# A change to a kernel

A Trainium2 kernel in raw Bass for eight cores. Each change is traced through the code before it is run; then its result is given, and at the end why.

## The inputs

From the reference program:

~~~python
D_MODEL = 1024
BATCH = 8
SEQ = 4096
DEPTH = 1
MLA_HEADS = 8
MLA_NOPE_DIM = 64
MLA_ROPE_DIM = 32
MLA_V_DIM = 64
MLA_Q_RANK = 384
MLA_KV_RANK = 256
MLA_QK_DIM = MLA_NOPE_DIM + MLA_ROPE_DIM
RET_HEADS = 4
RET_QK_DIM = 64
RET_V_DIM = 128
CHUNK = 128
Q_BLOCK = 128
MLA_WIDTH = MLA_HEADS * MLA_V_DIM
RET_WIDTH = RET_HEADS * RET_V_DIM
D_MIX = MLA_WIDTH + RET_WIDTH
IN_SPLITS = (MLA_Q_RANK, MLA_KV_RANK, MLA_ROPE_DIM,
             RET_HEADS * RET_QK_DIM, RET_HEADS * RET_QK_DIM, RET_WIDTH, RET_WIDTH)
IN_COLS = sum(IN_SPLITS)
D_FF = ((8 * D_MODEL + 3 * 256 - 1) // (3 * 256)) * 256
ROPE_BASE = 10000.0
EPS = 1e-6
kernel_name = "hybrid_mla_retention_sandwich_adaln"
def setup_inputs(seed: int = 0) -> dict:
    key = jax.random.key(seed)
    ks = jax.random.split(key, 24)
    L = DEPTH
    nrm = lambda k, shape, fan_in: jax.random.normal(k, shape, jnp.float32) * fan_in ** -0.5
    gain = lambda k, n: 1.0 + 0.05 * jax.random.normal(k, (L, n), jnp.float32)
    return {
        "x": jax.random.normal(ks[0], (BATCH, SEQ, D_MODEL), jnp.float32),
        "c": jax.random.normal(ks[1], (BATCH, D_MODEL), jnp.float32),
        "positions": (jax.random.randint(ks[2], (BATCH, 1), 0, 512, jnp.int32)
                      + jnp.arange(SEQ, dtype=jnp.int32)[None, :]),
        "w_ada": 0.5 * nrm(ks[3], (L, D_MODEL, 6 * D_MODEL), D_MODEL),
        "b_ada": 0.01 * jax.random.normal(ks[4], (L, 6 * D_MODEL), jnp.float32),
        "pre_norm_mix": gain(ks[5], D_MODEL),
        "w_in": nrm(ks[6], (L, D_MODEL, IN_COLS), D_MODEL),
        "q_a_norm": gain(ks[7], MLA_Q_RANK),
        "w_q_b": nrm(ks[8], (L, MLA_Q_RANK, MLA_HEADS * MLA_QK_DIM), MLA_Q_RANK),
        "kv_a_norm": gain(ks[9], MLA_KV_RANK),
        "w_kv_b": nrm(ks[10], (L, MLA_KV_RANK, MLA_HEADS * (MLA_NOPE_DIM + MLA_V_DIM)), MLA_KV_RANK),
        "mla_out_norm": gain(ks[11], MLA_WIDTH),
        "ret_gn_gain": gain(ks[12], RET_WIDTH),
        "w_out": nrm(ks[13], (L, D_MIX, D_MODEL), D_MIX),
        "post_norm_mix": gain(ks[14], D_MODEL),
        "pre_norm_ffn": gain(ks[15], D_MODEL),
        "w_gate": nrm(ks[16], (L, D_MODEL, D_FF), D_MODEL),
        "w_up": nrm(ks[17], (L, D_MODEL, D_FF), D_MODEL),
        "w_down": nrm(ks[18], (L, D_FF, D_MODEL), D_FF),
        "post_norm_ffn": gain(ks[19], D_MODEL),
    }
~~~

## The kernel

This version passes the check below. Parts that the changes do not touch are left out, as marked.

~~~python
import contextlib
import numpy as np
import concourse.bass as bass
import concourse.mybir as mybir
from concourse.bass_utils import run_bass_kernel_spmd
F32 = mybir.dt.float32
BF16 = mybir.dt.bfloat16
I32 = mybir.dt.int32
AF = mybir.ActivationFunctionType
ALU = mybir.AluOpType
T = 4096
D = 1024
NSB = 8
DFF = 2816
NJ = 22
NZ = 2208
EPS = 1e-6
PI = float(np.pi)
SCALE = float(96 ** -0.5)
MAGIC = 12582912.0
C1 = 6.28125
C2 = 2 * PI - C1
BASE = 16512
ARENA = 212800
VROW = 4 * 8 * 66
KZ = ARENA - 8 * 8192
VZ = KZ - 8 * 2 * VROW
# ... lines 28 to 32 left out
RL = R6 + 6144
# ... lines 34 to 38 left out
GROUPS = [(0, 384), (384, 288), (672, 512), (1184, 512), (1696, 512)]
ADA = [6, 7, 8, 9, 4, 5, 10, 11]
ORDER = [6, 7, 5, 4, 3, 2, 1, 0]
LOOK = 3
FILL = 0.42
F_AT = {0: ("g", 4), 2: ("u", 4), 4: ("d", 1), 6: ("g", 5), 7: ("u", 5)}
SQ = [0, 3, 8, 13]
SQ0 = [5, 8, 11, 13]
NPT = 5
SM = {}
# ... lines 49 to 53 left out
    def __init__(self, sem):
        self.sem = sem
        self.count = 0
        self.at = {}
    def tick(self, *event, by=1):
        self.count += by
        self.at[event] = self.count
        return self.sem, by
    def land(self, *event):
        return self.tick(*event, by=16)
class Quiet:
    def __getattr__(self, name):
        return lambda *a, **k: self
class Engine:
    def __init__(self, e, counting):
        self.e = e
        self.counting = counting
        self.passed = {}
    def wait_ge(self, signal, *event):
        if self.counting:
            return
        v = signal.at[event]
        if v > self.passed.get(id(signal), 0):
            self.passed[id(signal)] = v
            self.e.wait_ge(signal.sem, v)
class Names:
    pass
def bcast(v, dims):
    return bass.AP(v.tensor, v.offset, [list(v.ap[0])] + [list(d) for d in dims])
def squares_at(sb):
    return SQ if sb else SQ0
# ... lines 85 to 95 left out
        return p[1] >= 6 and p[2] % 2 == 1
    if k == "h2":
        return p[1] == 0 and p[2] % 2 == 1
    if k == "op":
        return p[1] >= 5
    return k == "g"
class Plan:
    def __init__(self):
        self.seat = {}
        self.users = {}
        self.turn = {}
        self.slots = stage_a(self)
        self.bridge = bridge(self)
        self.before_scores = [self.users[b] for b in range(4)]
        self.before_acc = [self.users[4 + n] for n in range(2)]
        self.items, rest = stage_b(self)
        fill_banks(self, self.items)
        for b in range(4):
            self.users[b] = ("scores",)
        for b in (4, 5):
            self.users[b] = ("sums",)
        self.steps = stage_c(rest)
        step_banks(self, self.steps)
        self.score_events()
        self.follow_up()
        self.row_uses()
    def score_events(self):
        self.masks = []
        self.ends = []
        self.first_item = {}
        self.last_item = {}
        self.w_loads = {}
        left = {8 * si + h: 4 * s + 4 for si, s in enumerate(ORDER) for h in range(8)}
        for k, (si, units, now) in enumerate(self.items):
            self.first_item.setdefault(si, k)
            self.last_item[si] = k
            self.masks.append(any(kb >= 4 * ORDER[si] for u in units for h, kb, o, c0 in u))
            ends = []
            for u in units:
                for h, kb, o, c0 in u:
                    left[8 * si + h] -= 1
                    if left[8 * si + h] == 0:
                        ends.append(8 * si + h)
            self.ends.append(ends)
        for i, (key, si) in enumerate(W_AT.items()):
            self.w_loads.setdefault(self.first_item[si] + 4, []).append(key)
        k6 = self.first_item[6]
        self.x6_load = {k6 + 4: [0, 1], k6 + 12: [2], k6 + 14: [3]}
        self.x6 = {k6 + 11: 0, k6 + 13: 1, k6 + 19: 2, k6 + 21: 3}
    def follow_up(self):
        self.pool_at = {}
        self.dve_at = {}
        self.sp_at = {}
        self.row_at = {}
        for k, (si, units, now) in enumerate(self.items):
            for p in now:
                if p[0] == "op" and p[3:] == (1, 3):
                    self.pool_at.setdefault(k + 2, []).append(p)
                elif p == ("yst", 5):
                    for j in range(4):
                        self.row_at[k + j] = (5, j)
                    self.pool_at.setdefault(k + 4, []).append(p)
                elif p[0] == "yst":
                    self.pool_at.setdefault(k + 1, []).append(p)
                elif p[0] == "fin":
                    for hf in range(2):
                        self.pool_at.setdefault(k + 2 + hf, []).append(p + (hf,))
                    self.sp_at.setdefault(k + 4, []).append(p)
                elif p[0] == "qr":
                    self.pool_at.setdefault(k + 2, []).append(p)
                elif p[0] == "o":
                    n = 4 * p[1] + p[2]
                    self.pool_at.setdefault(k + 1, []).append(("state", n))
                    self.dve_at.setdefault(k + 2, []).append(n)
                    self.pool_at.setdefault(k + 3, []).append(("gated", n))
                    self.sp_at.setdefault(k + 4, []).append(("gated", n))
                if p == ("k", 3, 6):
                    for i in range(16):
                        self.sp_at.setdefault(k + 2 + 3 * i, []).append(("wo", i))
                        self.pool_at.setdefault(k + 8 + 3 * i, []).append(("wo", i))
        n = len(self.items)
        self.pool_rest = [p for k in sorted(self.pool_at) if k >= n for p in self.pool_at[k]]
        self.sp_rest = [p for k in sorted(self.sp_at) if k >= n for p in self.sp_at[k]]
    def row_uses(self):
        at = []
        for i, st in enumerate(self.steps):
            for p in st[-1]:
                if p[0] == "x2":
                    at.append((i, p))
            if st[0] == "d" and st[3] == 1:
                at.append((i, ("out", st[1], st[2])))
        self.out_done = max(st[2] for st in self.steps if st[0] == "f" and st[1] == 0 and any(p[0] == "op" for p in st[3])) + 1
        self.xf_list = [p for i, p in at]
        self.xf = {p: n for n, p in enumerate(self.xf_list)}
        self.f_loads = {}
        self.f_stores = {}
        for n, (i, p) in enumerate(at):
            start = at[n - 2][0] if n >= 2 else self.out_done
            self.f_loads.setdefault(start, []).append(p)
            if p[0] == "out":
                self.f_stores.setdefault(i, []).append(p[1:])
    def sit(self, p, banks, ring):
        i = self.turn.get(ring, 0)
        self.turn[ring] = i + 1
        b = banks[i % len(banks)]
        self.seat[p] = (b, self.users.get(b))
        self.users[b] = p
Z = (0, 1, 2, 3)
X = (4, 5)
def stage_a(P):
    slots = []
    for c2, b in enumerate((4, 5, 6, 3)):
        P.sit(("t", 0, c2), (b,), "first")
    for sb in range(NSB):
        if sb == 0:
            zs = [(j, g) for j in range(4) for g in (0, 1)] + [(j, g) for g in (2, 3, 4) for j in range(4)]
        else:
            zs = [(j, g) for j in range(4) for g in range(5)]
        pv = sb - 1
        at = {i: [] for i in range(20)}
        if sb > 0:
            at[1].append(("rk", pv))
            at[2].append(("rq", pv))
            at[3].append(("ck", pv))
            at[4].append(("cqa", pv))
            at[5] += [("v", pv, 0), ("v", pv, 1)]
            at[6] += [("v", pv, 2), ("v", pv, 3)]
            at[7].append(("cqb", pv))
# ... lines 224 to 235 left out
        else:
            for i, p in enumerate([("qr", 0, 0, 0), ("qr", 0, 0, 1), ("qn", 0, 0), ("qn", 0, 1), ("qr", 0, 1, 0), ("qr", 0, 1, 1), ("qn", 0, 2), ("qn", 0, 3)]):
                at[11 + i].append(p)
        for i, (j, g) in enumerate(zs):
# ... lines 240 to 249 left out
COST = {"k": 0.44, "qr": 0.66, "qn": 0.66, "yst": 0.1, "yt": 0.46, "yg": 0.2, "op": 0.44, "fin": 0.1, "rk": 0.46, "rq": 0.46, "ck": 0.46, "cqa": 0.46,
        "cqb": 0.46, "v": 0.44, "s": 0.3, "u": 0.24, "o": 0.46, "wo": 0.3, "h2": 0.46}
FB = (6, 7)
def bridge(P):
    lst = [("k", 0, t) for t in range(3)] + [("rk", 7), ("o", 6, 3), ("rq", 7), ("ck", 7), ("cqa", 7), ("cqb", 7)]
    lst += [("v", 7, j) for j in range(4)] + [("k", 0, t) for t in range(3, 7)]
    for p in lst:
        if p[0] == "o":
            P.sit(p, (7,), "o")
        else:
            P.sit(p, (4, 5, 6), "b")
    return lst
def out_pieces(si):
    lst = [("yst", si), ("yg", si, 0), ("yg", si, 1), ("yt", si, 0), ("yt", si, 1)]
    for j in range(4):
        for hf in range(2):
            lst += [("op", si, j, hf, q) for q in range(4)]
            if hf == 1 and j > 0:
                lst.insert(len(lst) - 2, ("fin", si, j - 1))
            if hf == 0 and j + 2 < 4:
                lst.append(("yg", si, j + 2))
            if hf == 1 and j + 2 < 4:
                lst.append(("yt", si, j + 2))
    lst.append(("fin", si, 3))
    return lst
def joined(lists):
    out = []
    for o in lists:
        if out and o and out[-1][0] == "fin" and o[0][0] == "yst":
            a = o.index(("op", o[0][1], 0, 0, 3)) + 1
            o = o[:a] + [out.pop()] + o[a:]
        k = [p[0] for p in o].index("yt") if o and o[0][0] == "yst" else 0
        if k and ("op", o[0][1] - 1, 3, 1, 0) in out:
            a = out.index(("op", o[0][1] - 1, 3, 0, 0)) if ("op", o[0][1] - 1, 3, 0, 0) in out else 0
            out[a:a] = o[:1]
            b = out.index(("op", o[0][1] - 1, 3, 1, 0))
            out[b:b] = o[1:k]
            out += o[k:]
        else:
            out += o
    return out
def woven(q, o):
    lst = []
    while o[:1] and any(p[0] == "op" and p[4] > 0 for p in o[:2 if o[0][0] == "fin" else 1]):
        lst, o = lst + o[:1], o[1:]
    lst, q = lst + q[:2], q[2:]
    while q or o:
        n = 1
        while o[:1] and o[0][0] == "op" and n < len(o) and (o[n - 1][0] == "fin" or o[n - 1][4] < 3):
            n += 1
        lst += q[:1] + o[:n]
        q, o = q[1:], o[n:]
    return lst
def q_pieces(si):
    return [("qr", si, 0, 0), ("qr", si, 0, 1), ("qn", si, 0), ("qn", si, 1), ("qr", si, 1, 0), ("qr", si, 1, 1), ("qn", si, 2), ("qn", si, 3)]
def heads_items(s):
    units = []
    for h in range(8):
        full = [[(h, kb, 0, 0)] for kb in range(4 * s)]
        if h % 2 == 0:
            k = max(0, len(full) - 6)
            full[k:k] = [[(h, 4 * s + 2, 0, 256), (h + 1, 4 * s + 2, 256, 256)]]
        units += [[(h, 4 * s, 0, 0)], [(h, 4 * s + 1, 0, 128), (h, 4 * s + 3, 384, 384)]] + full
    return [units[k:k + 2] for k in range(0, len(units), 2)]
def stage_b(P):
    items = []
    rest = []
    for si, s in enumerate(ORDER):
        its = heads_items(s)
        n = len(its)
        if si == 0:
            fill = [("k", 1, t) for t in range(7)]
            for j in range(4):
                fill += [("s", 7, j), ("u", 7, j), ("k", j, 7), ("o", 7, j)] + [("k", 2, t) for t in (2 * j, 2 * j + 1) if t < 7]
            fill += [("k", 3, t) for t in range(7)] + q_pieces(1)
            n = 80
        elif si < 7:
            fill = woven(q_pieces(si + 1), joined([rest, out_pieces(si - 1)]))
        else:
            fill = woven([("h2", 0, c2) for c2 in range(4)], joined([rest, out_pieces(6)]))
        total = sum(COST[p[0]] for p in fill)
        if si > 0:
            total = min(total, FILL * n)
        done, used = 0, 0.0
        for i, u in enumerate(its):
            now = []
            while done < len(fill) and used < total * min(i + 1, n) / n - 1e-6:
                if fill[done][0] == "yst" and i < LOOK:
                    break
                now.append(fill[done])
                used += COST[fill[done][0]]
                done += 1
            items.append((si, u, now))
        rest = fill[done:]
    return items, rest
def stage_c(rest):
    late = joined([rest, out_pieces(7)])
    steps = []
    for si in range(NSB):
        for jj in range(NJ):
            now = []
            if si == 0:
                now, late = late[:10], late[10:]
                if jj in (17, 18, 20, 21):
                    now = now + [("x2", 1, (17, 18, 20, 21).index(jj))]
                if jj == NJ - 1:
                    now, late = now + late, []
            elif si < NSB - 1:
                if jj in (4, 6, 8, 10):
                    now = [("x2", si + 1, (jj - 4) // 2)]
                if jj in (13, 14, 15, 16):
                    now = [("h2", si + 1, jj - 13)]
            steps.append(("f", si, jj, now))
        for j in range(4):
            for hf in range(2):
                now = []
                if si == 0 and 2 <= 2 * j + hf < 6:
                    now = [("h2", 1, 2 * j + hf - 2)]
                steps.append(("d", si, j, hf, now))
    return steps
def fill_banks(P, items):
    held = {}
    for k, (si, u, now) in enumerate(items):
        for p in now:
            fill_bank(P, p, [b for b in FB if held.get(b, 0) <= k] or FB, "f")
            if p[0] == "o":
                held[P.seat[p][0]] = k + 6
def step_banks(P, steps):
    for st in steps:
        for p in st[-1]:
            fill_bank(P, p, (0, 1), "c")
        if st[0] == "f":
            P.sit(("g", st[1], st[2]), (2, 3), "g")
            P.sit(("up", st[1], st[2]), (4, 5), "up")
        else:
            P.sit(("d", st[1], st[2], st[3]), ((4, 5), (6, 7))[st[2] % 2], "d")
def fill_bank(P, p, banks, ring):
    if p[0] in ("yst", "yg", "fin", "wo", "x2"):
        return
    if p[0] == "op":
        if p[4] == 0:
            P.sit(("op", p[1], p[2], p[3], 3), banks, ring)
        return
    P.sit(p, banks, ring)
def make_tiles(nc, m):
    def sb(name, off, cols, dt=F32):
        return nc.alloc_sbuf_tensor_at(name, [128, cols], dt, offset=BASE + off)[:, :]
    def ring(name, off, n, cols, dt=F32):
        step = cols * (2 if dt == BF16 else 4)
        return [sb(f"{name}{i}", off + i * step, cols, dt) for i in range(n)]
# ... lines 400 to 417 left out
    m.rd = ring("rd", 2688, 4, 16)
    m.yst = ring("yst", 2944, 2, 32)
    m.yag = ring("yag", 3200, 2, 16)
    m.ss = ring("ss", 3328, 2, 16)
# ... lines 422 to 496 left out
    m.ygb = [sb("ygb0", R1 + 4096, 512, BF16), sb("ygb1", R4 + 6144, 512, BF16)]
    m.yg = [sb("yg0", RL, 512), sb("yg1", R10 + 2048, 512)]
    W = {}
    for i, k in enumerate((("g", 0), ("u", 0), ("u", 1), ("g", 2), ("g", 3), None, ("u", 3), ("g", 4))):
# ... lines 501 to 523 left out
W_AT = {("g", 0): 2, ("u", 0): 2, ("g", 1): 2, ("u", 1): 3, ("g", 2): 4, ("u", 2): 4, ("g", 3): 5, ("u", 3): 7, ("d", 0): 7}
class Signals:
    def __init__(self, ctx, nc):
        self.every = []
        def sig(name):
            self.every.append(Signal(ctx.enter_context(nc.semaphore(name))))
            return self.every[-1]
        def sigs(name, n):
            return [sig(f"{name}_{i}") for i in range(n)]
# ... lines 533 to 580 left out
def ym_of(si):
    return 2 if si == 7 else si % 2
def took(S, p):
    return S.act_took if on_act(p) else S.dve_took
def wait_free(pe, S, P, old):
    if old is None:
        return
    if old[0] == "scores":
        pe.wait_ge(S.exps, len(P.items) - 1)
    elif old[0] == "sums":
        pe.wait_ge(S.normed, 63)
    else:
        pe.wait_ge(took(S, old), *old)
def pe_program(pe, m, S, P, dr):
    ps, pb = m.ps, m.pb
    def bank_of(p):
        b, old = P.seat[p]
        wait_free(pe, S, P, old)
        return b
    def chain(out, lst):
        x = None
        for i, (l, r) in enumerate(lst):
            x = pe.e.matmul(out, lhsT=l, rhs=r, start=i == 0, stop=i == len(lst) - 1)
        return x
    def turn(lst):
        x = None
        for out, i in lst:
            x = pe.e.transpose(out=out, in_=i, identity=m.identb)
        return x
    def tokens(sb, c2):
        b = bank_of(("t", sb, c2))
        pe.wait_ge(S.dve_did, "xn", sb, 3)
        turn([(pb[b][:, q * 512 + j * 128:q * 512 + (j + 1) * 128], m.xn[:, j * D + (c2 * 2 + q) * 128:j * D + (c2 * 2 + q + 1) * 128])
              for q in range(2) for j in range(4)]).then_inc(*S.made.tick("t", sb, c2))
    def z(sb, j, g):
        b = bank_of(("z", sb, j, g))
        pe.wait_ge(S.dve_took, "t", sb, 2)
        pe.wait_ge(S.act_took, "t", sb, 3)
        if sb == 0:
            pe.wait_ge(S.l_w1[g], 0)
        a, n = GROUPS[g]
        hT = m.hT[sb % 2]
        chain(ps[b][:, 0:n], [(hT[:, c * 512 + j * 128:c * 512 + (j + 1) * 128], m.W1v[:, c, a:a + n]) for c in range(8)]).then_inc(
            *S.made.tick("z", sb, j, g))
    def tiles4(ring, sb):
        return [ring[(4 * sb + j) % 6] for j in range(4)]
    def piece(p):
# ... lines 628 to 630 left out
        elif k in ("rk", "rq"):
# ... lines 632 to 706 left out
        elif k == "k":
# ... lines 708 to 716 left out
            chain(ps[b], [(m.Wk[:, c * 512 + pr * 128:c * 512 + (pr + 1) * 128], ck[:, c * 512:(c + 1) * 512]) for c in range(2)]).then_inc(*S.made.tick(*p))
        elif k in ("qr", "qn"):
            si = p[1]
            b = bank_of(p)
            cq = latent_q(si)
            col = 512 + p[3] * 256 + p[2] * 128 if k == "qr" else p[2] * 128
            chain(ps[b], [(m.Wq[:, c * 1024 + col:c * 1024 + col + 128], cq[:, c * 512:(c + 1) * 512]) for c in range(3)]).then_inc(*S.made.tick(*p))
        elif k == "yt":
# ... lines 725 to 750 left out
    def latent_q(si):
        cq = m.cqT[(0, 1)[si % 2 == 0]]
        if si == 0:
            pe.wait_ge(S.act_took, "cqa", 6)
            pe.wait_ge(S.dve_took, "cqb", 6)
            pe.wait_ge(S.pool_did, "Wq", 5)
        elif si == 1:
            pe.wait_ge(S.dve_took, "cqb", 7)
        else:
            pe.wait_ge(S.l_cq[si % 2], si)
        return cq
# ... lines 762 to 779 left out
    pend = [P.items[i] for i in range(len(P.items))]
    for k in range(len(pend) + LOOK):
        if k < len(pend):
            si, units, now = pend[k]
# ... lines 784 to 812 left out
            x.then_inc(*S.scores.tick(k))
        if k >= LOOK:
            i = k - LOOK
            si, units, _ = pend[i]
            s = ORDER[si]
# ... lines 818 to 848 left out
    for st in P.steps:
        si = st[1]
        h2T = m.h2T[si % 2]
        if st[0] == "f":
# ... lines 853 to 858 left out
            for nm, key in (("g", ("g", si, jj)), ("u", ("up", si, jj))):
                b = bank_of(key)
                W = m.ffw[(nm, g_)]
# ... lines 862 to 865 left out
        else:
# ... lines 867 to 869 left out
            for g_ in range(6):
                n = 4 if g_ < 5 else 2
                W = m.ffw[("d", g_)]
# ... lines 873 to 881 left out
def act_program(a, m, S, P, dr):
    ps, pb = m.ps, m.pb
    def run(out, in_, func, **kw):
        return a.e.activation(out=out, in_=in_, func=func, **kw)
    def squares(sb, j):
        n = 4 * sb + j
        a.wait_ge(S.l_x[n % 3], n)
        if n >= 3:
            a.wait_ge(S.dve_did, "xn", (n - 3) // 4, (n - 3) % 4)
        if sb > 0 and j == 0:
            a.wait_ge(S.made, "t", sb - 1, 3)
        run(m.xn[:, j * D:(j + 1) * D], m.xt[n % 3], AF.Square, scale=1.0 / 32.0, accum_out=m.xst[n % 3][:, 0:1]).then_inc(*S.act_did.tick("sq", sb, j))
    def empty_tokens(sb, c2):
        b = P.seat[("t", sb, c2)][0]
        a.wait_ge(S.made, "t", sb, c2)
        a.wait_ge(S.dve_did, "a1")
        hT = m.hT[sb % 2]
        for q in range(2):
            c = c2 * 2 + q
            x = run(hT[:, c * 512:(c + 1) * 512], pb[b][:, q * 512:(q + 1) * 512], AF.Identity, scale=m.a1[:, c:c + 1], bias=m.sh1[:, c:c + 1])
        x.then_inc(*S.act_took.tick("t", sb, c2))
# ... lines 903 to 918 left out
    def z_second(sb, j, g):
        if g == 1:
            b = P.seat[("z", sb, j, 0)][0]
            n = 4 * sb + j
            a.wait_ge(S.pool_did, "lst", sb, j)
            if n >= 6:
                a.wait_ge(S.made, "cqb", (n - 6) // 4)
            run(m.cqn[n % 6], ps[b][:, 0:384], AF.Copy, scale=m.lst[n % 4][:, 2:3]).then_inc(*S.act_took.tick("z", sb, j, 0))
    def piece(p):
        k = p[0]
        if k == "yst" and p[1] > 5:
            for j in range(4):
                row_square(p[1], j)
        if not on_act(p) or k == "z" or k == "op" and p[4] < 3:
            return
        b = P.seat[p][0]
# ... lines 935 to 984 left out
    def row_square(si, j):
        a.wait_ge(S.normed, 8 * si + 7)
        a.wait_ge(S.pool_did, "sv", si - 2)
        if si > 5 or j > 0:
            a.wait_ge(S.act_did, "row", si if j else si - 1, j - 1 if j else 3)
        run(m.jk2, m.ym[ym_of(si)][:, j * 512:(j + 1) * 512], AF.Square, scale=512 ** -0.5, accum_out=m.ss[si % 2][:, j:j + 1]).then_inc(
            *S.act_did.tick("row", si, j))
    def normal(sb, j):
        n = 4 * sb + j
        b = P.seat[("o", sb, j)][0]
        a.wait_ge(S.dve_did, "gs", n)
        if n >= 2:
            a.wait_ge(S.s_yg[n % 2], n - 2)
        for h in range(4):
            x = run(m.yn[n % 2][:, h * 128:(h + 1) * 128], ps[b][:, h * 128:(h + 1) * 128], AF.Identity, scale=m.gs[n % 2][:, h:h + 1],
                    bias=m.gs[n % 2][:, 4 + h:5 + h])
        x.then_inc(*S.act_took.tick("o", sb, j))
# ... lines 1002 to 1041 left out
    for k, (si, units, now) in enumerate(P.items):
# ... lines 1043 to 1051 left out
    for st in P.steps:
        si = st[1]
# ... lines 1054 to 1071 left out
        for p in now:
            if p[0] in ("op", "yst"):
                piece(p)
            if p[0] == "x2":
# ... lines 1076 to 1083 left out
def first_squares(a, m, S, j):
    a.wait_ge(S.l_xg[j % 2], j)
    if j >= 2:
        a.wait_ge(S.dve_did, "xn2", 0, j - 2)
    if j == 0:
        a.wait_ge(S.weighed, 47)
    a.e.activation(out=m.xn2[:, j * D:(j + 1) * D], in_=m.x6[j % 2], func=AF.Square, scale=1.0 / 32.0, accum_out=m.xst2[j % 2][:, 0:1]).then_inc(
        *S.act_did.tick("x2", 0, j))
def keys_room(eng, S, t):
    if t >= 1:
        eng.wait_ge(S.made, "z", 7, 3, 4)
        eng.wait_ge(S.dve_took, "z", 7, 3, 2)
    else:
        eng.wait_ge(S.pool_did, "qp", 0, 1)
def dve_program(v, m, S, P, dr):
    ps, pb = m.ps, m.pb
    def tt(out, x, y, op):
        return v.e.tensor_tensor(out=out, in0=x, in1=y, op=op)
    def ts(out, x, s1, op0, s2=None, op1=None):
        if s2 is None:
            return v.e.tensor_scalar(out=out, in0=x, scalar1=s1, scalar2=None, op0=op0)
        return v.e.tensor_scalar(out=out, in0=x, scalar1=s1, scalar2=s2, op0=op0, op1=op1)
    def stt(out, x, sc, y, op0, op1):
        return v.e.scalar_tensor_tensor(out=out, in0=x, scalar=sc, in1=y, op0=op0, op1=op1)
    def cp(out, x):
        return v.e.tensor_copy(out=out, in_=x)
    def own(x, *event):
        x.then_inc(*S.dve_did.tick(*event))
        v.wait_ge(S.dve_did, *event)
    def sm(nm, i, n=1):
        return m.smallc[:, SM[nm] + i:SM[nm] + i + n]
    def sine_angles(nm, n, ang):
        k1, red = m.kk1[:, 0:n], m.red[:, 0:n]
        own(ts(k1, ang, 1.0 / (2 * PI), ALU.mult, MAGIC, ALU.add), nm, 1)
        own(ts(k1, k1, -MAGIC, ALU.add), nm, 2)
        own(stt(red, k1, -C1, ang, ALU.mult, ALU.add), nm, 3)
        own(stt(k1, k1, -C2, red, ALU.mult, ALU.add), nm, 4)
        ts(k1, k1, -3.14159, ALU.max, 3.14159, ALU.min).then_inc(*S.dve_did.tick("k1" + nm))
    def cosine_angles(nm, n, ang):
        k2, red = m.kk2[:, 0:n], m.red[:, 0:n]
        own(ts(k2, ang, 1.0 / (2 * PI), ALU.mult, 0.25, ALU.add), nm, 5)
        own(ts(k2, k2, MAGIC, ALU.add, -MAGIC, ALU.add), nm, 6)
        own(stt(red, k2, -C1, ang, ALU.mult, ALU.add), nm, 7)
        own(stt(k2, k2, -C2, red, ALU.mult, ALU.add), nm, 8)
        own(ts(k2, k2, PI / 2, ALU.add, 3.14159, ALU.min), nm, 9)
        ts(k2, k2, -3.14159, ALU.max).then_inc(*S.dve_did.tick("k2" + nm))
    def scale_tokens(sb, j):
        n = 4 * sb + j
        v.wait_ge(S.pool_did, "xst", sb, j)
        ts(m.xn[:, j * D:(j + 1) * D], m.xt[n % 3], m.xst[n % 3][:, 1:2], ALU.mult).then_inc(*S.dve_did.tick("xn", sb, j))
    def empty_tokens(sb, c2):
        b = P.seat[("t", sb, c2)][0]
        v.wait_ge(S.made, "t", sb, c2)
        hT = m.hT[sb % 2]
        for q in range(2):
            c = c2 * 2 + q
            x = ts(hT[:, c * 512:(c + 1) * 512], pb[b][:, q * 512:(q + 1) * 512], m.a1[:, c:c + 1], ALU.mult, m.sh1[:, c:c + 1], ALU.add)
        x.then_inc(*S.dve_took.tick("t", sb, c2))
# ... lines 1142 to 1187 left out
    def own_norm(n):
        sb, j = n // 4, n % 4
        b = P.seat[("o", sb, j)][0]
        v.wait_ge(S.made, "o", sb, j)
        if n >= 2:
            v.wait_ge(took(S, ("o", (n - 2) // 4, (n - 2) % 4)), "o", (n - 2) // 4, (n - 2) % 4)
        for h in range(4):
            x = v.e.bn_stats(out=m.bs[n % 2][:, h * 6:(h + 1) * 6], in_=ps[b][:, h * 128:(h + 1) * 128])
        own(x, "bs", n)
        for h in range(4):
            x = v.e.bn_aggr(out=m.ba[n % 2][:, h * 2:(h + 1) * 2], in_=m.bs[n % 2][:, h * 6:(h + 1) * 6])
        x.then_inc(*S.dve_did.tick("ba", n))
    def gain_shift(n):
        v.wait_ge(S.pool_did, "gs", n)
        bav = m.ba[n % 2][:, 0:8].rearrange("p (h t) -> p t h", t=2)
        stt(m.gs[n % 2][:, 4:8], bav[:, 0], -1.0, m.gs[n % 2][:, 0:4], ALU.mult, ALU.mult).then_inc(*S.dve_did.tick("gs", n))
    def normal(n):
        sb, j = n // 4, n % 4
        b = P.seat[("o", sb, j)][0]
        v.wait_ge(S.dve_did, "gs", n)
        v.wait_ge(S.s_yg[n % 2], n - 2)
        for h in range(4):
            x = ts(m.yn[n % 2][:, h * 128:(h + 1) * 128], ps[b][:, h * 128:(h + 1) * 128], m.gs[n % 2][:, h:h + 1], ALU.mult,
                   m.gs[n % 2][:, 4 + h:5 + h], ALU.add)
        x.then_inc(*S.dve_took.tick("o", sb, j))
    def piece(p):
# ... lines 1214 to 1287 left out
        elif k == "k" and not on_act(p):
# ... lines 1289 to 1294 left out
            x.then_inc(*S.dve_took.tick(*p))
        elif k == "qr":
            si, q4, sw = p[1:]
            tab = (m.CqA if si == 0 else m.Cq)[sw]
# ... lines 1299 to 1301 left out
            if si == 0 and sw == 0 and q4 == 0:
                v.wait_ge(S.made, "t", 7, 3)
            if q4 == 1 or si > 1:
                v.wait_ge(S.pool_did, "qp", si if q4 == 1 else si - 1, 1 - q4)
            tt(qt, ps[P.seat[p][0]], tab, ALU.mult).then_inc(*S.dve_took.tick(*p))
        elif k == "qn" and not on_act(p):
# ... lines 1308 to 1316 left out
            x.then_inc(*S.dve_took.tick(*p))
        elif k == "yst" and p[1] < 5:
            si = p[1]
            ym, st, ag, ss = m.ym[ym_of(si)], m.yst[si % 2], m.yag[si % 2], m.ss[si % 2]
            v.wait_ge(S.normed, 8 * si + 7)
            for j in range(4):
                x = v.e.bn_stats(out=st[:, j * 6:(j + 1) * 6], in_=ym[:, j * 512:(j + 1) * 512])
            own(x, "yst", si)
            for j in range(4):
                x = v.e.bn_aggr(out=ag[:, j * 2:(j + 1) * 2], in_=st[:, j * 6:(j + 1) * 6])
# ... lines 1327 to 1331 left out
            stt(ss[:, 0:4], ss[:, 0:4], EPS, av[:, 1], ALU.add, ALU.add).then_inc(*S.dve_did.tick("ss", si))
        elif k == "yg":
            si, j = p[1:]
            n = 4 * si + j
            v.wait_ge(S.pool_did, "sv", si)
            v.wait_ge(S.l_yg[n % 2], n)
            if n >= 2:
                v.wait_ge(S.made, "yt", (n - 2) // 4, (n - 2) % 4)
            ts(m.ygb[n % 2], m.yg[n % 2], m.sv[si % 2][:, j:j + 1], ALU.mult).then_inc(*S.dve_did.tick("ygb", n))
        elif k == "yt":
            si, j = p[1:]
# ... lines 1343 to 1347 left out
        elif k == "op":
# ... lines 1349 to 1363 left out
            if hf == 1:
# ... lines 1365 to 1367 left out
                stt(m.bag[n % 3][:, 2:3], m.bag[n % 3][:, 0:1], m.bag[n % 3][:, 0:1], m.bag[n % 3][:, 1:2], ALU.mult, ALU.add).then_inc(
                    *S.dve_did.tick("bag", n))
        elif k == "fin":
            si, j = p[1:]
            n = 4 * si + j
# ... lines 1373 to 1389 left out
    def scale2(si, j, src):
        n = 4 * si + j
        v.wait_ge(S.pool_did, "xst2", si, j)
        ts(m.xn2[:, j * D:(j + 1) * D], src, m.xst2[n % 2][:, 1:2], ALU.mult).then_inc(*S.dve_did.tick("xn2", si, j))
# ... lines 1394 to 1445 left out
    pend = P.items
    for k in range(len(pend) + LOOK):
        if k >= LOOK:
            for n in P.ends[k - LOOK]:
                si, h = n // 8, n % 8
                o3 = ps[4 + n % 2][:, 0:260].rearrange("p (j v) -> p j v", v=65)
# ... lines 1452 to 1468 left out
        si = st[1]
# ... lines 1470 to 1493 left out
def pool_program(g, m, S, P, dr):
    def tt(out, x, y, op):
        return g.e.tensor_tensor(out=out, in0=x, in1=y, op=op)
    def ts(out, x, s1, op0, s2, op1):
        return g.e.tensor_scalar(out=out, in0=x, scalar1=s1, scalar2=s2, op0=op0, op1=op1)
    def own(x, *event):
        x.then_inc(*S.pool_did.tick(*event))
        g.wait_ge(S.pool_did, *event)
    def sm(nm, i, n=1):
        return m.smallc[:, SM[nm] + i:SM[nm] + i + n]
    def x_stat(sb, j):
        n = 4 * sb + j
        st = m.xst[n % 3]
        g.wait_ge(S.act_did, "sq", sb, j)
        own(ts(st[:, 1:2], st[:, 0:1], EPS, ALU.add, 1.0, ALU.mult), "xs", sb, j)
        tt(st[:, 1:2], st[:, 1:2], m.mhalf[:, 0:1], ALU.pow).then_inc(*S.pool_did.tick("xst", sb, j))
    def z_part(sb, j, gi):
        n = 4 * sb + j
        if gi == 1:
            st = m.lst[n % 4]
            g.wait_ge(S.act_did, "zq", sb, j, 1)
            own(ts(st[:, 2:4], st[:, 0:2], EPS, ALU.add, 1.0, ALU.mult), "ls", sb, j)
            tt(st[:, 2:4], st[:, 2:4], m.mhalf[:, 0:2], ALU.pow).then_inc(*S.pool_did.tick("lst", sb, j))
        elif gi == 2:
            g.wait_ge(S.dve_took, "z", sb, j, 2)
            if n >= 6:
                g.wait_ge(S.made, "u", (n - 6) // 4, (n - 6) % 4)
            tt(m.rqk[n % 6], m.r1[n % 2], m.r2[n % 2], ALU.add).then_inc(*S.pool_did.tick("rqk", sb, j))
    def rope_part(sb, j):
        n = 4 * sb + j
        g.wait_ge(S.dve_did, "kp", sb, j)
        if n >= 6:
            g.wait_ge(S.made, "cqb", (n - 6) // 4)
        tt(m.kpn[n % 6], m.kp1[n % 2], m.kp2[n % 2], ALU.add).then_inc(*S.pool_did.tick("kpn", sb, j))
    def state(n):
        g.wait_ge(S.made, "o", n // 4, n % 4)
        g.wait_ge(S.dve_took, "u", n // 4, n % 4)
        g.e.tensor_copy(out=m.Sbf, in_=m.Sf).then_inc(*S.pool_did.tick("Sbf", n))
    def spread(n):
        g.wait_ge(S.dve_did, "ba", n)
        gs = m.gs[n % 2]
        bav = m.ba[n % 2][:, 0:8].rearrange("p (h t) -> p t h", t=2)
        own(tt(gs[:, 0:4], bav[:, 1], sm("epw", 0, 4), ALU.add), "g0", n)
        tt(gs[:, 0:4], gs[:, 0:4], m.mhalf, ALU.pow).then_inc(*S.pool_did.tick("gs", n))
    def gated(n):
        p = ("o", n // 4, n % 4)
        g.wait_ge(took(S, p), *p)
        g.wait_ge(S.dve_took, "z", n // 4, n % 4, 4)
        tt(m.yn[n % 2], m.yn[n % 2], m.sg[n % 6], ALU.mult).then_inc(*S.pool_did.tick("yn", n))
    def ada_load(i):
        if i > 0:
            g.wait_ge(S.made, "ada", i - 1)
        ch = ADA[i]
        g.e.dma_start(out=m.wadab.rearrange("p (c n) -> p c n", c=8), in_=dr["w_ada"][:, ch * 512:(ch + 1) * 512].rearrange("(c p) n -> p c n", p=128)).then_inc(
            *S.l_wada.land(i))
    def ada_gain(i):
        ch = ADA[i]
        vec, hf = ch // 2, ch % 2
        if vec == 2:
            g.wait_ge(S.dve_took, "ada", i)
            g.wait_ge(S.l_gp, i)
            tt(m.G1b[:, hf * 512:(hf + 1) * 512], m.bb, m.gp, ALU.mult).then_inc(*S.pool_did.tick("G1b", hf))
        elif vec == 5:
            g.wait_ge(S.dve_took, "ada", i)
            g.wait_ge(S.l_gp, i)
            tt(m.gp, m.bb, m.gp, ALU.mult).then_inc(*S.pool_did.tick("g2", hf))
    def load_w(k):
        nm, i = k
        n = 4 if i < 5 else 2
        W = m.ffw[k]
        if nm == "d":
            g.e.dma_start(out=W.rearrange("p (c n) -> p c n", c=n), in_=dr["wd"][i * 512:i * 512 + n * 128, :].rearrange("(c p) n -> p c n", p=128)).then_inc(
                *S.l_w[k].land(0))
        else:
            g.e.dma_start(out=W.rearrange("p (c n) -> p c n", c=8), in_=dr["w" + nm][:, i * 512:i * 512 + n * 128].rearrange("(c p) n -> p c n", p=128)).then_inc(
                *S.l_w[k].land(0))
    def piece(p):
        k = p[0]
        if k == "qr" and p[3] == 1:
            si, q4 = p[1:3]
            qt = m.qtA if si == 0 else m.qt
# ... lines 1575 to 1581 left out
        elif k == "wo":
# ... lines 1583 to 1585 left out
            if i == 0:
                g.wait_ge(S.pool_did, "yn", 31)
                g.wait_ge(S.made, "o", 7, 3)
            ts(m.Wo[:, c * D + hf * 512:c * D + (hf + 1) * 512], m.yg[i % 2], m.ogh[:, c:c + 1], ALU.mult, 0.0, ALU.add).then_inc(*S.pool_did.tick("Wo", i))
        elif k == "yst":
            si = p[1]
            if si >= 2:
# ... lines 1593 to 1600 left out
        elif k == "op" and p[3] == 1 and p[4] == 3:
# ... lines 1602 to 1606 left out
            tt(b[:, 3:4], b[:, 3:4], m.mhalf[:, 0:1], ALU.pow).then_inc(*S.pool_did.tick("bag", n))
        elif k == "fin":
            n = 4 * p[1] + p[2]
            g.wait_ge(S.l_xt3[n % 2], n)
# ... lines 1611 to 1615 left out
    def x2_stat(si, j):
        n = 4 * si + j
        st = m.xst2[n % 2]
        g.wait_ge(S.act_did, "x2", si, j)
        own(ts(st[:, 1:2], st[:, 0:1], EPS, ALU.add, 1.0, ALU.mult), "xs2", si, j)
        tt(st[:, 1:2], st[:, 1:2], m.mhalf[:, 0:1], ALU.pow).then_inc(*S.pool_did.tick("xst2", si, j))
    def w1_load(gi):
        c0, n = GROUPS[gi]
        g.e.dma_start(out=m.W1v[:, :, c0:c0 + n], in_=dr["w1"][:, c0:c0 + n].rearrange("(c p) n -> p c n", p=128)).then_inc(*S.l_w1[gi].land(0))
# ... lines 1625 to 1691 left out
    for k, (si, units, now) in enumerate(P.items):
        if P.masks[k]:
# ... lines 1694 to 1701 left out
            x.then_inc(*S.masked.tick(k))
        for p in P.pool_at.get(k, []):
            if p[0] == "state":
                state(p[1])
# ... lines 1706 to 1721 left out
    for st in P.steps:
        si = st[1]
        now = st[-1]
# ... lines 1725 to 1740 left out
        for p in now:
            if p[0] == "x2":
                x2_stat(p[1], p[2])
            elif p[0] == "fin":
                piece(p + (0, 1))
            else:
# ... lines 1747 to 1754 left out
def vt_room(eng, S, t):
    if t >= 5:
        eng.wait_ge(S.made, "ada", 7)
        eng.wait_ge(S.pool_did, "g2", 1)
        eng.wait_ge(S.s_g2, 7)
    if t >= 6:
        eng.wait_ge(S.pool_did, "Wk", 1)
    if t == 7:
        eng.wait_ge(S.l_Q[0], 0)
    if t in (2, 3):
        eng.wait_ge(S.s_tab, 0)
def scaled(g, m, S, i, sm):
    g.wait_ge(S.l_wst[i % 4], i)
    if i == 0:
        g.wait_ge(S.dve_did, "xn", 7, 3)
    if i < 6:
        c, hf = i // 2, i % 2
        g.e.tensor_scalar(out=m.Wq[:, c * 1024 + hf * 512:c * 1024 + (hf + 1) * 512], in0=m.wst[i % 4], scalar1=sm("qg", c), scalar2=0.0, op0=ALU.mult,
                          op1=ALU.add).then_inc(*S.pool_did.tick("Wq", i))
    else:
        c = i - 6
        g.e.tensor_scalar(out=m.Wk[:, c * 512:(c + 1) * 512], in0=m.wst[i % 4], scalar1=sm("kvg", c), scalar2=0.0, op0=ALU.mult, op1=ALU.add).then_inc(
            *S.pool_did.tick("Wk", c))
def sp_program(q, m, S, P, dr):
    def load(out, in_):
        return q.e.dma_start(out=out, in_=in_)
    def x_load(n):
        if n >= 3:
            q.wait_ge(S.dve_did, "xn", (n - 3) // 4, (n - 3) % 4)
        load(m.xt[n % 3], dr["x"][n * 128:(n + 1) * 128, :]).then_inc(*S.l_x[n % 3].land(n))
    def gain_loads(i):
        ch = ADA[i]
        vec, hf = ch // 2, ch % 2
        if vec in (2, 5):
            if i > 4:
                q.wait_ge(S.pool_did, "G1b" if i <= 6 else "g2", (i - 1) % 2)
            if i == 7:
                q.wait_ge(S.s_g2, 6)
            load(m.gp, bass.AP(dr["gpost1" if vec == 2 else "gpost2"].tensor, hf * 512, [[0, 128], [1, 512]])).then_inc(*S.l_gp.land(i))
            load(m.bb, bass.AP(dr["b_ada"].tensor, ch * 512, [[0, 128], [1, 512]])).then_inc(*S.l_bb.land(i))
    def yg_store(n):
        q.wait_ge(S.pool_did, "yn", n)
        load(dr["yg"][n * 128:(n + 1) * 128, :], m.yn[n % 2]).then_inc(*S.s_yg[n % 2].land(n))
    def lat_load(t):
        if t >= 3:
            q.wait_ge(S.made, "z", 7, 3, 4)
        q.wait_ge(S.s_ck, t)
        load(m.lat[t], dr["ckT"][t]).then_inc(*S.l_lat[t].land(t))
    def kpe_load(t, h0=0, h1=8):
        q.wait_ge(S.s_kp, t)
        if t > 0:
            q.wait_ge(S.made, "z", 7, 3, 4)
            q.wait_ge(S.dve_took, "z", 7, 3, 2)
        else:
            q.wait_ge(S.dve_took, "qr", 0, 1, 1)
        load(m.KT[t][64:96, h0 * 512:h1 * 512].rearrange("p (h n) -> p h n", h=h1 - h0), bass.AP(dr["kpT"].tensor, t * 512, [[T, 32], [0, h1 - h0], [1, 512]])).then_inc(
            *(S.l_kpe7 if t == 7 else S.l_kpe[h0 > 0]).land(t))
    def q_rows(si, q4):
        q.wait_ge(S.pool_did, "qp", si, q4)
        if si == 0 and q4 == 0:
            q.wait_ge(S.made, "z", 6, 3, 4)
        if si >= 2:
            q.wait_ge(S.scores, P.last_item[si - 2])
        qp = (m.qpA if si == 0 else m.qp)[q4]
        for i in range(4):
            h = q4 * 4 + i
            load(m.Q[si % 2][64:96, h * 512:(h + 1) * 512], qp[i * 32:(i + 1) * 32, :]).then_inc(*S.l_Q[si % 2].land(si))
    def tables(si):
        s = ORDER[si]
        q.wait_ge(S.s_tab, 0)
        for k in range(2):
            if si == 0:
                if k == 0:
                    q.wait_ge(S.made, "t", 7, 3)
                load(m.CqA[k], dr["tab"][k, s]).then_inc(*S.l_cqa.land(0))
            else:
                if si > 1:
                    q.wait_ge(S.dve_took, "qr", si - 1, 1, k)
                else:
                    q.wait_ge(S.dve_took, "s", 7, 3)
                    q.wait_ge(S.dve_took, "k", 3, 7)
                load(m.Cq[k], dr["tab"][k, s]).then_inc(*S.l_Cq[k].land(si))
    def latent_load(si):
        q.wait_ge(S.made, "qn", si - 2, 3)
        q.wait_ge(S.s_cq, ORDER[si])
        load(m.cqT[(0, 1)[si % 2 == 0]], dr["cqT"][ORDER[si]]).then_inc(*S.l_cq[si % 2].land(si))
    def yg_load(n):
        if n >= 2:
            q.wait_ge(S.dve_did, "ygb", n - 2)
        else:
            q.wait_ge(S.pool_did, "Wo", 14 + n)
        tb = ORDER[n // 4] * 4 + n % 4
        q.wait_ge(S.s_yg[tb % 2], 30 + tb % 2)
        load(m.yg[n % 2], dr["yg"][tb * 128:(tb + 1) * 128, :]).then_inc(*S.l_yg[n % 2].land(n))
    def xt3_load(n):
        if n >= 2:
            q.wait_ge(S.s_x1[n % 2], n - 2)
        else:
            q.wait_ge(S.pool_did, "yn", 31)
        tb = ORDER[n // 4] * 4 + n % 4
        load(m.xt3[n % 2], dr["x"][tb * 128:(tb + 1) * 128, :]).then_inc(*S.l_xt3[n % 2].land(n))
    def x1_store(n):
        tb = ORDER[n // 4] * 4 + n % 4
        q.wait_ge(S.pool_did, "x1", 2 * n + 1)
        load(dr["x1"][tb * 128:(tb + 1) * 128, :], m.xt3[n % 2]).then_inc(*S.s_x1[n % 2].land(n))
    def wo_load(i):
        if i >= 2:
            q.wait_ge(S.pool_did, "Wo", i - 2)
        elif i == 0:
            q.wait_ge(S.made, "k", 3, 2)
            q.wait_ge(S.dve_took, "k", 3, 6)
        c, hf = i // 2, i % 2
        load(m.yg[i % 2], dr["wout"][c * 128:(c + 1) * 128, hf * 512:(hf + 1) * 512]).then_inc(*S.l_yg[i % 2].land("wo", i))
    def wst_load(i):
        if i > 3:
            q.wait_ge(S.pool_did, "Wq", i - 4)
        else:
            q.wait_ge(S.made, "ada", 7)
        if i < 6:
            src = dr["wq"][(i // 2) * 128:(i // 2 + 1) * 128, (i % 2) * 512:(i % 2 + 1) * 512]
        else:
            src = dr["wkv"][(i - 6) * 128:(i - 5) * 128, 0:512]
        load(m.wst[i % 4], src).then_inc(*S.l_wst[i % 4].land(i))
# ... lines 1878 to 1893 left out
    for sb, i, j, g, pieces in P.slots:
# ... lines 1895 to 1898 left out
            load(dr["g2"][:, 0:512], m.gp).then_inc(*S.s_g2.land(6))
        if sb in (3, 4) and i in (0, 11):
            gain_loads(2 * sb - 2 + (i > 0))
        if sb == 5 and i == 2:
            q.wait_ge(S.pool_did, "g2", 1)
            load(dr["g2"][:, 512:1024], m.gp).then_inc(*S.s_g2.land(7))
        if sb > 0 and i == 5:
            q.wait_ge(S.act_took, "ck", sb - 1)
            load(dr["ckT"][sb - 1], m.ckT).then_inc(*S.s_ck.land(sb - 1))
        if sb > 0 and i == 9:
            q.wait_ge(S.dve_took, "cqb", sb - 1)
            q.wait_ge(S.act_took, "cqa", sb - 1)
            if sb - 1 < 6:
                load(dr["cqT"][sb - 1], m.cqT[0]).then_inc(*S.s_cq.land(sb - 1))
            load(dr["kpT"][:, (sb - 1) * 512:sb * 512], m.kpT[0:32, :]).then_inc(*S.s_kp.land(sb - 1))
        if sb == 1 and 3 <= i < 19:
            if i == 3:
                q.wait_ge(S.act_did, "sinf")
            for k, hf, hd, t_ in tabs[i - 3:i - 2]:
                load(bass.AP(dr["tab"].tensor, (k * NSB * 128 + hd * 32 + hf * 16) * 512, [[128 * 512, NSB], [512, 16], [1, 512]]), t_).then_inc(*S.s_tab.land(0))
        if sb > 0 and i in (12, 17):
            yg_store(4 * (sb - 1) + i // 5 - 2)
        if sb > 1 and i in (2, 7):
            yg_store(4 * (sb - 2) + 2 + i // 5)
        if sb == 6 and 5 <= i < 9:
            wst_load(i - 5)
        if sb == 6 and 16 <= i:
            wst_load(i - 12)
        if sb == 7:
            if i == 0:
                tables(0)
            if i == 8:
                for t in range(3):
                    lat_load(t)
            for p in pieces:
                if p[0] == "qr" and p[3] == 1:
                    q_rows(0, p[2])
    yg_store(26)
    for t in range(3, 7):
        lat_load(t)
    for hs in ((0, 2), (2, 8)):
        for t in (6, 0, 1, 2, 3, 4, 5):
            kpe_load(t, *hs)
    yg_store(27)
    q.wait_ge(S.dve_took, "cqb", 7)
    load(dr["kpT"][:, 7 * 512:], m.kpT[0:32, :]).then_inc(*S.s_kp.land(7))
    for k, (si, units, now) in enumerate(P.items):
        first = k == 0 or P.items[k - 1][0] != si
        if k == 4:
            kpe_load(7)
        if first and si < 6:
            latent_load(si + 2)
        for p in P.sp_at.get(k, []):
            if p[0] == "gated":
                yg_store(p[1])
            elif p[0] == "wo":
                wo_load(p[1])
            else:
                out_moves(p, x1_store, xt3_load)
        for p in now:
            if p[0] == "qr" and p[3] == 1:
                q_rows(p[1], p[2])
                if p[2] == 1 and p[1] < 7:
                    tables(p[1] + 1)
            elif p[0] == "yg":
                n = 4 * p[1] + p[2]
                if n + 2 < 32:
                    yg_load(n + 2)
            if si == 0 and p == ("o", 7, 3):
                tables(1)
        if k == P.last_item[0]:
            yg_load(0)
            yg_load(1)
            xt3_load(0)
            xt3_load(1)
        for j in P.x6_load.get(k, []):
            q.wait_ge(S.s_x1[j % 2], j)
            q.wait_ge(S.weighed, 47)
            if j >= 2:
                q.wait_ge(S.dve_did, "xn2", 0, j - 2)
            load(m.x6[j % 2], dr["x1"][(ORDER[0] * 4 + j) * 128:(ORDER[0] * 4 + j + 1) * 128, :]).then_inc(*S.l_xg[j % 2].land(j))
    for p in P.sp_rest:
        out_moves(p, x1_store, xt3_load)
    for i_, st in enumerate(P.steps):
        si, now = st[1], st[-1]
        for p in now:
            if p[0] == "fin":
                out_moves(p, x1_store, xt3_load)
            elif p[0] == "yg":
                n = 4 * p[1] + p[2]
                if n + 2 < 32:
                    yg_load(n + 2)
        if st[0] == "f" and si == 0 and st[2] == P.out_done:
            q.wait_ge(S.pool_did, "x1", 63)
            q.wait_ge(S.made, "op", 7, 3, 1, 3)
            q.wait_ge(S.s_x1[0], 30)
            q.wait_ge(S.s_x1[1], 31)
            q.wait_ge(S.s_g2, 7)
            load(m.G2b, dr["g2"]).then_inc(*S.l_G2b.land(0))
        for what in P.f_stores.get(i_, []):
            s2, j = what
            n = 4 * s2 + j
            tb = ORDER[s2] * 4 + j
            q.wait_ge(S.pool_did, "out", 2 * n + 1)
            i = P.xf[("out", s2, j)]
            load(dr["out"][tb * 128:(tb + 1) * 128, :], m.xf[i % 2]).then_inc(*S.s_out[i % 2].land(n))
        for key in P.f_loads.get(i_, []):
            i = P.xf[key]
            prev = P.xf_list[i - 2] if i >= 2 else None
            if prev is not None:
                if prev[0] == "out":
                    q.wait_ge(S.s_out[i % 2], 4 * prev[1] + prev[2])
                else:
                    q.wait_ge(S.dve_did, "xn2", prev[1], prev[2])
            tb = ORDER[key[1]] * 4 + key[2]
            q.wait_ge(S.s_x1[(4 * key[1] + key[2]) % 2], 4 * key[1] + key[2])
            load(m.xf[i % 2], dr["x1"][tb * 128:(tb + 1) * 128, :]).then_inc(*S.l_xf[i % 2].land(*key))
    q.wait_ge(S.s_out[0], 30 if P.xf[("out", 7, 2)] % 2 == 0 else 31)
    q.wait_ge(S.s_out[1], 31 if P.xf[("out", 7, 2)] % 2 == 0 else 30)
def out_moves(p, x1_store, xt3_load):
    n = 4 * p[1] + p[2]
    if n >= 1 and n + 1 < 32:
        xt3_load(n + 1)
    x1_store(n)
INPUTS = [("x", [T, D], F32), ("cT", [128, 8], F32), ("pos", [1, T], I32), ("posT", [128, 32], I32), ("w_ada", [D, 6 * D], F32), ("b_ada", [1, 6 * D], F32),
# ... lines 2024 to 2026 left out
SCRATCH = [("x1", [T, D], F32), ("g2", [128, D], F32), ("yg", [T, 512], F32), ("cqT", [NSB, 128, 3 * 512], BF16), ("ckT", [NSB, 128, 2 * 512], BF16),
           ("kpT", [32, T], BF16), ("tab", [2, NSB, 128, 512], F32)]
def build_nc():
    nc = bass.Bass("TRN2", target_bir_lowering=False)
    dr = {nm: nc.dram_tensor(nm, shape, dt, kind="ExternalInput").ap() for nm, shape, dt in INPUTS}
    dr["out"] = nc.dram_tensor("out", [T, D], F32, kind="ExternalOutput").ap()
    for nm, shape, dt in SCRATCH:
        dr[nm] = nc.dram_tensor(nm + "_scr", shape, dt).ap()
    P = Plan()
    with contextlib.ExitStack() as ctx:
        ctx.enter_context(nc.sbuf_tensor("arena", [128, ARENA // 4], F32))
        pairs = [ctx.enter_context(nc.psum_tensor(f"bank{i}", [128, 1024], F32)) for i in range(4)]
# ... lines 2039 to 2043 left out
        S = Signals(ctx, nc)
# ... lines 2045 to 2056 left out
def _consts():
# ... lines 2058 to 2076 left out
    invr = np.tile(inv_m, 8)[:, None].astype(f)
    return dict(ident=ident, tri=tri, dmask=dm.reshape(128, 512).astype(f), wkc=wkc.astype(f), invt=invt, invr=invr), epw.astype(f), dec.astype(f)
def _colmajor(v, n):
    return np.ascontiguousarray(np.asarray(v, np.float32).reshape(n, 128).T)
# ... lines 2081 to 2128 left out
_NC = None
def kernel(**inputs):
    global _NC
    if _NC is None:
        _NC = build_nc()
    maps = make_in_maps(inputs, list(range(8)))
    res = run_bass_kernel_spmd(_NC, maps, core_ids=list(range(8)))
    return np.stack([np.asarray(r["out"], np.float32) for r in res.results], axis=0)
~~~

## The check

Each version is built for the chip and then run in the instruction-level simulator with its race detector on. The run must end, and the outputs must be finite and agree with the reference within bounds. A version can fail by a data race, a semaphore race, a deadlock, NaN or inf, wrong values, a read of memory that it has not written, or a refusal by the build. The simulator fills memory that was never written with NaN and refuses most reads of bytes that still belong to an earlier tile. The race detector takes semaphore waits and drains, with what follows from them, as order. Queue order serves between TensorE's matmuls and transposes, except in the row-tile case below; on another engine it does not order a compute instruction's write after an earlier compute instruction's read, whatever the distance. It also counts as data races, when nothing orders them, two engines on one PSUM bank and 32-partition quadrant, reads included; two matmuls from different row tiles of one tiling mode into one bank and quadrant; and two Pool instructions in which different Q7 cores both read or both write the same 16 partitions, the cores being counted from each operand's start partition. A wait on an engine's compute instruction covers its earlier compute instructions. Most reads of SBUF or PSUM bytes last written under another tensor's name are refused, padding included.

## Change 1, to the kernel above

~~~diff
--- before.py
+++ after.py
@@ -329,7 +329,7 @@
             fill = woven([("h2", 0, c2) for c2 in range(4)], joined([rest, out_pieces(6)]))
         total = sum(COST[p[0]] for p in fill)
         if si > 0:
-            total = min(total, FILL * n)
+            total = min(total, FILL * n) if si < 5 else total
         done, used = 0, 0.0
         for i, u in enumerate(its):
             now = []
~~~

### Trace

1. The diff has one hunk, in `stage_b`. For `si` 5, 6 and 7, `total` is no longer capped at `FILL * n`. This moves fill pieces (`q_pieces`, `out_pieces`, `h2`) between items and shrinks `rest`. It alters seats in banks 6 and 7 and the item numbers in `pool_at`, `row_at` and `sp_at`. No shape, tile or semaphore is new.

2. Item counts. `heads_items(s)` yields 8·(2+4s)+4 units, paired into 10+16s items. `ORDER` makes these 106, 122, 90, 74, 58, 42, 26, 10. Stage `si` 6 therefore begins at item 492 and `si` 7 at 518. One `out_pieces` costs 0.1+0.8+1.84+14.08+0.4 = 17.22, and `q_pieces` 5.28, together 22.5.
Old caps were 17.64, 10.92 and 4.2 for `si` 5, 6, 7. Stage 4's cap of 24.36 did not bind, so `rest` entering stage 5 is empty in both versions.

3. Stage 5 (42 items, 0.536 per item). `woven` gives qr, qr, qn, yst, qn, yg0, qr, yg1, qr, yt0 and so on. By hand: `yst 4` lands at local item 3, yg0 at 5, yt0 at 8. `pool_at` puts the `yst` work at k+1 = 4. Pool is well ahead of both consumers, so this stage's start holds. All 22.5 is now placed and `rest` becomes `[]`, where the old version carried about 4.7 over.

4. Stage 6 (26 items, 0.865 per item). With `rest` empty, `joined` no longer finds `("op", 4, 3, 1, 0)` in `out`. The branch that put `yst` and the first `yg` pieces ahead of the previous block's last ops therefore does not run. The fill is qr, qr, qn, yst, qn, yg0, qr(7,1,0), yg1, qr(7,1,1), yt0, qn, yt1, qn, op...
Item 0 (target 0.865): qr, qr, used 1.32. Item 1 (1.73): qn, 1.98. Item 2: `yst` is next and `i < LOOK` breaks. Item 3 (3.46): yst 2.08, qn 2.74, yg0 2.94, qr(7,1,0) 3.60. Item 4 (4.33): yg1, qr(7,1,1), 4.46. Item 5 (5.19): yt0, qn.
Globally: `yst 5` and yg0 at 495, yt0 at 497.

5. When is `sv 5` made? `elif p == ("yst", 5)` sets `row_at[k + j] = (5, j)` for items 495 to 498 and `pool_at` at k+4 = 499. Does anything need it before 499? DVE's `yg` has `v.wait_ge(S.pool_did, "sv", si)`, and yg0 belongs to item 495. DVE stops there until Pool finishes item 499's work.

6. Can PE reach the scores for 498 and 499 meanwhile? At 497 PE takes yt0. Seats alternate between banks 6 and 7, so yt0's seat was last used by qr(7,1,0), two seated pieces before (qr(7,1,1) lies between; `yst` and `yg` take no seat). `wait_free` does `pe.wait_ge(took(S, old), *old)`, and `qr` is emptied by DVE: `tt(qt, ps[...], tab, ALU.mult).then_inc(*S.dve_took...)`. That instruction follows yg0 in item 495, so DVE has not issued it. PE stops in item 497. The transpose's own need for `ygb` points the same way; its wait is left out.

7. Can Pool reach 499 without PE? Pool's loop masks first: `if P.masks[k]`. With s = 1, each pair of heads gives 13 units, diagonal at 0, 1, 2, 7, 8. Unit 13 falls in local item 6 and units 14 and 15 in item 7, so `masks[498]` and `masks[499]` are true. The mask's wait lines are left out, but masking needs item 498's exponentials, hence scores 498. PE issues those in iteration 498, after the piece of 497 wherever it sits within that iteration. ACT offers another closure: row (5,3) is set at 498 on ACT, beside exponentials that need those same scores, and `sv 5` needs that row.

8. The cycle: DVE (yg0) waits for Pool's `sv 5`; Pool waits for exponentials of 498; ACT waits for PE's scores; PE (yt0) waits for DVE's `took` of qr(7,1,0). The Trainium skill says the engines have separate instruction streams meeting only through semaphores, and DVE is strict FIFO, so nothing skips past yg0.

9. Stage 7 (10 items, 1.906 per item). `yst 6` is held to local item 3, where the target is 7.62, so yst, yg, yg, yt, yt and ops all land in item 521. Pool's `yst 6` is at 522, behind a diagonal mask (s = 0 masks every item). The same cycle recurs, tighter.

10. Tail: `late` is `out_pieces(7)`, 45 pieces at ten per step, so `out_done` becomes 5. First loads of `xf` come earlier, behind the `G2b` step's waits. No fault was found there, and execution does not get that far.

11. Weighing: the cycle at items 495 to 499 does not depend on timing, since every edge is program order or a semaphore wait. The unseen lines are mask and exponential waits whose data need is clear. Forecast: the run stalls in stage 6 with DVE, PE, Pool and ACT waiting on each other.

Verdict before the run: it deadlocks (chance of passing: 5 in 100).

### Result

The version deadlocked.

~~~text
DeadlockException: Deadlock detected!
simulate(): machine quiescent with 5 timeline(s) still parked — deadlock:
  Core 0: PL waits for SP, SP waits for PL.
  Core 0: PL is stuck at I-22755 (EventSemaphore, just before kernel.py:1496): l_xt3_1 (Sem167) is 144 and must be >= 160. SP I-23974 (DMACopy, kernel.py:1780) would add 16, but comes 7 instructions after I-23967, where SP is stuck; 6 more instructions would add to it.
  Core 0: SP is stuck at I-23967 (EventSemaphore, just before kernel.py:1780): pool_did (Sem105) is 456 and must be >= 459. PL I-22757 (TensorTensor, kernel.py:1496) would add 1, but comes 2 instructions after I-22755, where PL is stuck; 281 more instructions would add to it.
  Core 0: DVE is stuck at I-20497 (EventSemaphore, just before kernel.py:1104): pool_did (Sem105) is 456 and must be >= 462. PL I-22757 (TensorTensor, kernel.py:1496) would add 1, but comes 2 instructions after I-22755, where PL is stuck; 281 more instructions would add to it.
  Core 0: ACT is stuck at I-17308 (EventSemaphore, just before kernel.py:885): scores (Sem106) is 498 and must be >= 499. PE I-9870 (Matmult, kernel.py:811) would add 1, but comes 16 instructions after I-9854, where PE is stuck; 29 more instructions would add to it.
  Core 0: PE is stuck at I-9854 (EventSemaphore, just before kernel.py:608): dve_took (Sem102) is 388 and must be >= 389. DVE I-20501 (TensorTensor, kernel.py:1101) would add 1, but comes 4 instructions after I-20497, where DVE is stuck; 284 more instructions would add to it.
~~~

## Why change 1 failed

Another version passed the same check. Against the failing version:

~~~diff
--- before.py
+++ after.py
@@ -150,19 +150,21 @@
         for k, (si, units, now) in enumerate(self.items):
             for p in now:
                 if p[0] == "op" and p[3:] == (1, 3):
-                    self.pool_at.setdefault(k + 2, []).append(p)
+                    self.pool_at.setdefault(k + 2 * (si < 7), []).append(p)
                 elif p == ("yst", 5):
                     for j in range(4):
                         self.row_at[k + j] = (5, j)
                     self.pool_at.setdefault(k + 4, []).append(p)
                 elif p[0] == "yst":
-                    self.pool_at.setdefault(k + 1, []).append(p)
+                    self.pool_at.setdefault(k + (si < 7), []).append(p)
                 elif p[0] == "fin":
                     for hf in range(2):
-                        self.pool_at.setdefault(k + 2 + hf, []).append(p + (hf,))
-                    self.sp_at.setdefault(k + 4, []).append(p)
+                        self.pool_at.setdefault(k + (2 + hf) * (si < 7), []).append(p + (hf,))
+                    self.sp_at.setdefault(k + (4 if si < 7 else 1), []).append(p)
                 elif p[0] == "qr":
                     self.pool_at.setdefault(k + 2, []).append(p)
+                    if p[3] == 1:
+                        self.sp_at.setdefault(k + 2, []).append(p)
                 elif p[0] == "o":
                     n = 4 * p[1] + p[2]
                     self.pool_at.setdefault(k + 1, []).append(("state", n))
@@ -327,14 +329,18 @@
             fill = woven(q_pieces(si + 1), joined([rest, out_pieces(si - 1)]))
         else:
             fill = woven([("h2", 0, c2) for c2 in range(4)], joined([rest, out_pieces(6)]))
+        if ("yst", 5) in fill:
+            fill.remove(("yst", 5))
         total = sum(COST[p[0]] for p in fill)
-        if si > 0:
-            total = min(total, FILL * n) if si < 5 else total
+        if 0 < si < 5:
+            total = min(total, FILL * n)
+        if fill[-1][0] == "fin":
+            total -= COST["fin"]
         done, used = 0, 0.0
         for i, u in enumerate(its):
-            now = []
+            now = [("yst", 5)] if (si, i) == (6, LOOK + 1) else []
             while done < len(fill) and used < total * min(i + 1, n) / n - 1e-6:
-                if fill[done][0] == "yst" and i < LOOK:
+                if fill[done][0] == "yst" and i < LOOK or fill[done][0] == "yg" and si == 6 and i < LOOK + 5:
                     break
                 now.append(fill[done])
                 used += COST[fill[done][0]]
@@ -1953,14 +1959,14 @@
                 yg_store(p[1])
             elif p[0] == "wo":
                 wo_load(p[1])
+            elif p[0] == "qr":
+                q_rows(p[1], p[2])
+                if p[2] == 1 and p[1] < 7:
+                    tables(p[1] + 1)
             else:
                 out_moves(p, x1_store, xt3_load)
         for p in now:
-            if p[0] == "qr" and p[3] == 1:
-                q_rows(p[1], p[2])
-                if p[2] == 1 and p[1] < 7:
-                    tables(p[1] + 1)
-            elif p[0] == "yg":
+            if p[0] == "yg":
                 n = 4 * p[1] + p[2]
                 if n + 2 < 32:
                     yg_load(n + 2)
~~~

Uncapping stage 5 puts all of `out_pieces(4)` inside items 450 to 491. At 22.5/42 per item, `("fin", 4, 2)` falls in 489 and `("fin", 4, 3)` in 491. `follow_up` then gives Pool's first half of `("fin", 4, 3)` item 493, and SP's `out_moves` for `("fin", 4, 2)`, which holds `xt3_load(19)`, also item 493. Stage 6 opens with both first `qr` pieces in item 492. SP runs `q_rows(7, 0)` there at once, waiting for `"qp"`, which Pool does at k + 2 = 494.

Pool at 493 needs `l_xt3_1` at 160, the tenth odd load, n = 19. SP at 492 needs `pool_did` 459: the two `fin` halves, as `x1_store`'s `2 * n + 1` counts them, then `"qp"`. DVE, PE and ACT queue behind Pool.

The deciding rule, from code and message, is that each engine's program order and its waits form a cycle.

In the kernel that passed first, the same inline `q_rows` was safe: the cap pushed the last `fin` of block 4 past those `qr` pieces.

Hunk 3 with hunk 1's `sp_at` entry moves `q_rows(7, 0)` to 494, after the load; hunk 2's `total -= COST["fin"]` also defers the last `fin`. By the code either one breaks this cycle; only the two together were run. A chip would hang too (not run): the Trainium skill names unsatisfiable waits as a cause of hangs.

The trace in hindsight. The deadlock was forecast by a different first cycle. Step 6 decided it, and the message confirms PE waiting for DVE and DVE for Pool. Step 8's "Pool waits for exponentials of 498" is false for this run: Pool waits for `l_xt3_1` at item 493. Step 11's "stalls in stage 6 with DVE, PE, Pool and ACT waiting on each other" omits SP; the reported cycle is Pool and SP only. The trace never followed the end of stage 5 or SP's `q_rows`.

Its own cycle rests partly on left-out mask waits. The run does not test Pool's edge, though hunk 2's delay of `yg` in stage 6 fits it. In the passing version block 5's `yg` comes no earlier than item 500, where Pool's `yst` 5 work now also falls, and step 9's delay of `yst` 6 on Pool is gone.

To carry over. When a schedule cap is removed, compare at each stage boundary the item offsets of every engine pair that wait on each other: here SP's inline `q_rows` at k, Pool's `"qp"` at k + 2, and the previous block's `fin` load at k + 4.
